# A change to a kernel

A Trainium2 kernel in Tile. Each change is traced through the code before it is run; then its result is given, and at the end why.

## The inputs

From the reference program:

~~~python
D_MODEL = 2048
BATCH = 1
SEQ = 256
DEPTH = 1
N_MIXERS = 3
GRID_W = 64
BRANCH_W = D_MODEL
NORM_EPS = 1e-6
POOL_WINDOWS = (2, 4, 8, 16)
N_POOL_GROUPS = 4
POOL_GROUP_DIM = BRANCH_W // N_POOL_GROUPS
GLA_HEADS = 4
GLA_KEY_W = D_MODEL // 2
GLA_VAL_W = BRANCH_W
GLA_DK = GLA_KEY_W // GLA_HEADS
GLA_DV = GLA_VAL_W // GLA_HEADS
GLA_LOWRANK = 16
GLA_TAU = 16.0
GLA_CHUNK = 64
ATTN_HEAD_DIM = 128
ATTN_HEADS = BRANCH_W // ATTN_HEAD_DIM
ATTN_KV_HEADS = 4
ATTN_GROUP = ATTN_HEADS // ATTN_KV_HEADS
ATTN_Q_W = ATTN_HEADS * ATTN_HEAD_DIM
ATTN_KV_W = ATTN_KV_HEADS * ATTN_HEAD_DIM
ATTN_BLOCK = 128
ROPE_AXIS_DIM = ATTN_HEAD_DIM // 2
ROPE_THETA = 10000.0
DEPTH_2 = 2
CHUNK = 64
N_MIXERS_2 = 2
EPS = 1e-6
A_HEADS = 16
A_HEAD_DIM = 128
A_INNER = A_HEADS * A_HEAD_DIM
CONV_K = 4
B_HEADS = 16
B_HEAD_DIM = 128
B_INNER = B_HEADS * B_HEAD_DIM
LEFT_CHUNKS = 8
BAND = (LEFT_CHUNKS + 1) * CHUNK
REL_CLIP = 256
_drawn_inputs = setup_inputs
def setup_inputs(seed=0):
    out = dict(first_inputs(seed))
    for name, value in second_inputs(seed + 1).items():
        if name != "x":
            out[name + "_2"] = value
    return out
def setup_inputs(seed=0):
    import zlib
    import numpy as np
    out = dict(_drawn_inputs(seed))
    spreads = {}
    factors = {'b_mod': 3.402,
     'norm_w_2': 3.201,
     'a_out_norm_w_2': 5.351,
     'b_q_norm_w_2': 8.0,
     'b_k_norm_w_2': 8.0}
    for name, (base, spread) in spreads.items():
        noise = np.random.default_rng([zlib.crc32(name.encode()), seed]).standard_normal(out[name].shape)
        drawn = base * np.exp(spread * noise) if base else spread * noise
        out[name] = __import__('jax').numpy.asarray(drawn.astype(out[name].dtype))
    for name, factor in factors.items():
        out[name] = (out[name] * factor).astype(out[name].dtype)
    return out
~~~

## The kernel

This version passes the check below. Parts that the changes do not touch are left out, as marked.

~~~python
from collections import deque
from contextlib import ExitStack
import concourse.bass as bass
import concourse.tile as tile
from concourse import mybir
from concourse._compat import with_exitstack
F32 = mybir.dt.float32
F32R = mybir.dt.float32r
I32 = mybir.dt.int32
AF = mybir.ActivationFunctionType
ALU = mybir.AluOpType
PSUM = bass.MemoryType.PSUM
DRAM = bass.MemoryType.DRAM
T = 256
D = 2048
P = 128
NCH = D // P
EPS = 1e-6
HG = 4
NG = 4
RAW = 5
HL = 3
LD = 5
LA = 2
LEAD = 4
BUDGET = 2.5
PRI = 400
@with_exitstack
def kernel_body(
    ctx: ExitStack,
    tc: tile.TileContext,
    x, c, w_mod, b_mod, pool_w_in, pool_w_grp, pool_scale, pool_w_out, final_norm_g,
    norm_w, a_w_in, a_conv_w, a_a_log, a_dt_bias, a_out_norm_w, a_w_out,
# ... lines 34 to 36 left out
):
    nc = tc.nc
    V, S, G, TE = nc.vector, nc.scalar, nc.gpsimd, nc.tensor
    const = ctx.enter_context(tc.tile_pool(name="const", bufs=1))
    wp = ctx.enter_context(tc.tile_pool(name="wp", bufs=1))
    actp = ctx.enter_context(tc.tile_pool(name="actp", bufs=1))
    psA = ctx.enter_context(tc.tile_pool(name="psA", bufs=4, space=PSUM))
    psS = ctx.enter_context(tc.tile_pool(name="psS", bufs=3, space=PSUM))
    psT = ctx.enter_context(tc.tile_pool(name="psT", bufs=1, space=PSUM))
    drp = ctx.enter_context(tc.tile_pool(name="drp", bufs=2, space=DRAM))
    pools = [ExitStack(), ExitStack(), ExitStack()]
    def ct(shape, name, dt=F32):
        return const.tile(shape, dt, name=name)
    def small(shape=None, name="s", dt=F32):
        return psS.tile(shape or [P, 512], dt, name=name, tag="s")
    def acc(name="acc"):
        return psA.tile([P, 512], F32, name=name, tag="acc")
    def rsq(dst, src, shape, nm):
        tmp = const.tile(shape, F32, name=nm, tag=nm)
        V.tensor_scalar(dst.bitcast(I32), src.bitcast(I32), 1, None, op0=ALU.logical_shift_right)
        V.tensor_scalar(dst.bitcast(I32), dst.bitcast(I32), -1.0, float(0x5F3759DF),
                        op0=ALU.mult, op1=ALU.add)
        for _ in range(3):
            V.tensor_tensor(tmp, dst, dst, op=ALU.mult)
            V.scalar_tensor_tensor(tmp, tmp, -0.5, src, op0=ALU.mult, op1=ALU.mult)
            V.scalar_tensor_tensor(dst, tmp, 1.5, dst, op0=ALU.add, op1=ALU.mult)
    def row_bcast(dst, cols):
        ps = small()
        for m in range(2):
            TE.matmul(ps[:, m * P:(m + 1) * P], cols[:, m:m + 1].to_broadcast([P, P]), ident,
                      start=True, stop=True)
        S.copy(dst, ps[:, 0:T])
    first, second = deque(), deque()
    def pump(budget):
        while budget > 0:
            q = first if first else second
            if not q:
                return
            try:
                budget -= next(q[0])
            except StopIteration:
                q.popleft()
    def drain(q):
        while q:
            g = q.popleft()
            for _ in g:
                pass
    act_h = [None] * NCH
    act_l = [None] * NCH
    def split(k, src):
        h = actp.tile([P, T], F32R, name=f"ah{k}", tag=f"ah{k}")
        l = actp.tile([P, T], F32R, name=f"al{k}", tag=f"al{k}")
        S.copy(h, src)
        V.tensor_tensor(l, src, h, op=ALU.subtract)
        act_h[k], act_l[k] = h, l
    def mm3(o, ah, al, bh, bl, start, stop):
        TE.matmul(o, ah, bh, start=start, stop=False)
        TE.matmul(o, ah, bl, start=False, stop=False)
        TE.matmul(o, al, bh, start=False, stop=stop)
    class Half:
        def __init__(self, unit, src, kg, half):
            self.unit, self.src, self.kg, self.half = unit, src, kg, half
        def load(self):
            r0 = self.kg * 512 + self.half * 256
            self.raw = wp.tile([P, 2, 512], F32, name="raw", tag="raw", bufs=RAW)
            nc.sync.dma_start(
                self.raw, self.src[r0:r0 + 256, self.unit.c0:self.unit.c0 + 512].rearrange("(k p) f -> p k f", p=P))
        def prep(self):
            self.hi = wp.tile([P, 2, 512], F32R, name="whi", tag="whi", bufs=HL)
            self.lo = wp.tile([P, 2, 512], F32R, name="wlo", tag="wlo", bufs=HL)
            with tc.high_priority(PRI):
                S.copy(self.hi, self.raw)
                V.tensor_tensor(self.lo, self.raw, self.hi, op=ALU.subtract)
        def mult(self):
            u = self.unit
            u.begin()
            i = u.halves.index(self)
            f, l = i == 0, i == len(u.halves) - 1
            hi, lo = self.hi, self.lo
            if u.kind == "as":
                for m in range(2):
                    ms = slice(m * P, (m + 1) * P)
                    for k in range(2):
                        kk = self.kg * 4 + self.half * 2 + k
                        mm3(u.ps[m], act_h[kk][:, ms], act_l[kk][:, ms], hi[:, k], lo[:, k],
                            f and k == 0, l and k == 1 and u.close)
            else:
                for j in range(4):
                    cs = slice(j * P, (j + 1) * P)
                    for k in range(2):
                        kk = self.kg * 4 + self.half * 2 + k
                        ah, al = u.act(kk) if u.act else (act_h[kk], act_l[kk])
                        mm3(u.ps[j // 2][:, (j % 2) * T:(j % 2 + 1) * T], hi[:, k, cs], lo[:, k, cs], ah, al,
                            f and k == 0 and j % 2 == 0, l and k == 1 and j % 2 == 1)
            if u.after:
                u.after(i)
            if l:
                u.end()
    class Unit:
        def __init__(self, kind, src, c0, kgs, done, before=None, after=None, act=None, close=True):
            self.kind, self.c0, self.done, self.before, self.after = kind, c0, done, before, after
            self.act, self.close = act, close
            self.ps = None
            self.halves = [Half(self, src, kg, h) for kg in kgs for h in range(2)]
        def begin(self):
            if self.ps is None:
                if self.before:
                    self.before()
                self.ps = [acc(), acc()]
        def end(self):
            ps = self.ps
            if self.kind == "ws":
                ps = [p.rearrange("p (a t) -> p a t", a=2) for p in ps]
            first.append(self.done(ps))
    items = []
    def add(u):
        items.extend(u.halves)
    p1 = pools[0].enter_context(tc.tile_pool(name="p1", bufs=1))
    ident = ct([P, P], "ident")
    nc.sync.dma_start(ident, ident_d)
    v1r = p1.tile([P, P], F32, name="v1r")
    v2r = p1.tile([P, P], F32, name="v2r")
    v3r = p1.tile([P, P], F32, name="v3r")
    def rows(ap):
        return ap.rearrange("o (k p) -> (o k) p", p=P)
# ... lines 162 to 166 left out
    cw_rows = a_conv_w.rearrange("o t (k p) -> (o t k) p", p=P)
    nc.gpsimd.dma_start(v2r, cw_rows[0:128])
    nc.gpsimd.dma_start(v3r[0:64], cw_rows[128:192])
    nc.gpsimd.dma_start(v3r[64:65], a_out_norm_w)
    nc.gpsimd.dma_start(v3r[65:66], b_q_norm_w)
    nc.gpsimd.dma_start(v3r[66:67], b_k_norm_w)
    xtok = []
    for m in range(2):
        for hf in range(2):
            xt = wp.tile([P, D // 2], F32, name=f"xtok{m}{hf}", tag=("whi", "wlo")[m], bufs=HL)
            nc.sync.dma_start(xt, x[0, m * P:(m + 1) * P, hf * 1024:(hf + 1) * 1024])
            xtok.append(xt)
    win = p1.tile([P, 2, 4, T], F32, name="win")
    flipm = ct([P, P], "flipm")
    kle = ct([P, P], "kle")
    kgt = ct([P, P], "kgt")
    alog = ct([P, 16], "alog")
    dtb = ct([P, 16], "dtb")
# ... lines 185 to 189 left out
    nc.gpsimd.dma_start(win, win_d)
    ones = ct([P, P], "ones")
    V.memset(ones, 1.0)
    vc1 = ct([P, P], "vc1")
    pv = small()
    TE.transpose(pv[:, 0:128], v1r, ident)
    S.copy(vc1, pv[:, 0:128])
    cT = vc1[:, 0:16]
    bmT = vc1[:, 16:64]
    fgT = vc1[:, 80:96]
    nw0T = vc1[:, 96:112]
    nw1T = vc1[:, 112:128]
    csil = ct([P, 16], "csil")
    th0 = ct([P, 16], "th0")
    S.activation(th0, cT, AF.Tanh, scale=0.5)
    V.tensor_scalar(th0, th0, 0.5, 0.5, op0=ALU.mult, op1=ALU.add)
    V.tensor_tensor(csil, th0, cT, op=ALU.mult)
# ... lines 207 to 211 left out
    V.tensor_tensor(fgnw, fgT, nw0T, op=ALU.mult)
# ... lines 213 to 221 left out
    def late_constants():
        pv2 = small()
        TE.transpose(pv2[:, 0:128], v2r, ident)
        TE.transpose(pv2[:, 128:128 + 67], v3r[0:67], ident[0:67, 0:67])
        S.activation(cwh.rearrange("p a b -> p (a b)"), pv2[:, 0:192], AF.Copy, scale=0.5)
        S.activation(onwh, pv2[:, 192:193], AF.Copy, scale=0.5)
        S.copy(kwc, pv2[:, 194:195])
        V.scalar_tensor_tensor(qkw, pv2[:, 193:194], float(P) ** -0.5, kwc, op0=ALU.mult, op1=ALU.mult)
        V.tensor_copy(kgt_r, kgt)
        V.tensor_copy(ones_r, ones)
        yield 0.6
    ss = ct([P, 2, 2], "ss")
    s0 = ct([P, 2], "s0")
    r0 = ct([P, 2], "r0")
    junk = p1.tile([P, D // 2], F32, name="junk")
    for m in range(2):
        for hf in range(2):
            S.activation(junk, xtok[2 * m + hf], AF.Square, accum_out=ss[:, m, hf:hf + 1])
    V.tensor_tensor(s0, ss[:, :, 0], ss[:, :, 1], op=ALU.add)
    V.tensor_scalar(s0, s0, 1.0 / D, EPS, op0=ALU.mult, op1=ALU.add)
    rsq(r0, s0, [P, 2], "rq2")
    Rb0 = p1.tile([P, T], F32, name="Rb0")
    row_bcast(Rb0, r0)
    res = []
    xn = []
    for k2 in range(NCH // 2):
        ps = small()
        for a in range(2):
            k = 2 * k2 + a
            for m in range(2):
                kc = (k % 8) * P
                TE.transpose(ps[:, a * T + m * P:a * T + (m + 1) * P],
                             xtok[2 * m + k // 8][:, kc:kc + P], ident)
        for a in range(2):
            k = 2 * k2 + a
            r = actp.tile([P, T], F32, name=f"res{k}", tag=f"res{k}")
            S.copy(r, ps[:, a * T:(a + 1) * T])
            res.append(r)
            n_ = p1.tile([P, T], F32, name=f"xn{k}")
            V.tensor_tensor(n_, r, Rb0, op=ALU.mult)
            xn.append(n_)
    sc1 = ct([P, 16], "sc1")
    sh = ct([P, 16], "sh")
    gate = ct([P, 16], "gate")
    def column_sums(a, w):
        ps = small()
        for j in range(w):
            TE.matmul(ps[:, j:j + 1], a[:, j * P:(j + 1) * P], ones[:, 0:1], start=True, stop=True)
        return ps
    def modulate(q):
        def done(a):
            ps = column_sums(a, 8)
            qs = slice(4 * q, 4 * q + 4)
            V.tensor_tensor(sc1[:, qs], ps[:, 4:8], bsc1[:, qs], op=ALU.add)
            V.tensor_tensor(sh[:, qs], ps[:, 0:4], bmT[:, qs], op=ALU.add)
            for k in range(4 * q, 4 * q + 4):
                h = p1.tile([P, T], F32, name="htmp", tag="ytmp", bufs=2)
                V.tensor_scalar(h, xn[k], sc1[:, k:k + 1], sh[:, k:k + 1], op0=ALU.mult, op1=ALU.add)
                split(k, h)
        return done
    def gating(q):
        def done(a):
            ps = column_sums(a, 8)
            qs = slice(8 * q, 8 * q + 8)
            V.tensor_tensor(gate[:, qs], ps[:, 0:8], bmT[:, 32 + 8 * q:40 + 8 * q], op=ALU.add)
        return done
    class Mod:
        def __init__(self, st, kk):
            self.st, self.kk = st, kk
        def load(self):
            self.raw = wp.tile([P, 2, 512], F32, name="raw", tag="raw", bufs=RAW)
            rs = slice(self.kk * P, (self.kk + 1) * P)
            ca, cb = self.st["cols"]
            if cb == ca + 512:
                nc.sync.dma_start(self.raw, w_mod[rs, ca:ca + 1024].rearrange("p (a f) -> p a f", a=2))
            else:
                nc.sync.dma_start(
                    self.raw,
                    w_mod[rs, :].rearrange("p (a f) -> p a f", f=cb - ca)[:, ca // (cb - ca):ca // (cb - ca) + 2,
                                                                         ca % (cb - ca):ca % (cb - ca) + 512])
        def prep(self):
            raw = self.raw.rearrange("p a f -> p (a f)")
            if self.kk == 0:
                self.st["a"] = p1.tile([P, 1024], F32, name="macc", tag="macc", bufs=2)
                V.tensor_scalar(self.st["a"], raw, csil[:, 0:1], None, op0=ALU.mult)
            else:
                V.scalar_tensor_tensor(self.st["a"], raw, csil[:, self.kk:self.kk + 1], self.st["a"],
                                       op0=ALU.mult, op1=ALU.add)
            if self.kk == NCH - 1:
                self.st["done"](self.st["a"])
        def mult(self):
            pass
    mods = []
    for q in range(4):
        st_ = {"cols": (q * 512, 2048 + q * 512), "done": modulate(q)}
        mods += [Mod(st_, kk) for kk in range(NCH)]
    for q in range(2):
        st_ = {"cols": (4096 + q * 1024, 4096 + q * 1024 + 512), "done": gating(q)}
        mods += [Mod(st_, kk) for kk in range(NCH)]
    u_sb = [[None] * 4 for _ in range(2)]
    g_sb = [[None] * 2 for _ in range(4)]
    pooled = {}
    def window(i):
        tiles = []
        for a in range(2):
            ps = small()
            for b in range(2):
                cs = slice((2 * a + b) * P, (2 * a + b + 1) * P)
                o = ps[:, b * T:(b + 1) * T]
                TE.matmul(o, u_sb[0][i][:, cs], win[:, 0, i, :], start=True, stop=False)
                TE.matmul(o[:, 120:T], u_sb[1][i][:, cs], win[:, 1, i, 120:T], start=False, stop=True)
            h = p1.tile([P, 2, T], F32R, name="plh", tag="plh", bufs=4)
            l = p1.tile([P, 2, T], F32R, name="pll", tag="pll", bufs=4)
            psv = ps.rearrange("p (b t) -> p b t", b=2)
            S.copy(h, psv)
            V.tensor_tensor(l, psv, h, op=ALU.subtract)
            tiles.append((h, l))
            yield 0.6
        pooled[i] = tiles
    def u_done(q, n):
        def done(pss):
            for m in range(2):
                if q == 0:
                    u_sb[m][n] = p1.tile([P, 512], F32, name=f"u{m}{n}")
                    S.copy(u_sb[m][n], pss[m])
                else:
                    V.tensor_tensor(u_sb[m][n], pss[m], u_sb[m][n], op=ALU.add)
                    yield 0.6
            if q == 3:
                yield from window(n)
        return done
    def g_done(q, n):
        def done(pss):
            for a in range(2):
                if q == 0:
                    g_sb[n][a] = p1.tile([P, 2, T], F32, name=f"g{n}{a}")
                    S.copy(g_sb[n][a], pss[a])
                else:
                    V.tensor_tensor(g_sb[n][a], pss[a], g_sb[n][a], op=ALU.add)
                    yield 0.6
                if q == 3:
                    gt_ = p1.tile([P, 2, T], F32, name="gth", tag="gth", bufs=2)
                    S.activation(gt_, g_sb[n][a], AF.Tanh, scale=0.5)
                    V.scalar_tensor_tensor(g_sb[n][a], gt_, 1.0, g_sb[n][a], op0=ALU.add, op1=ALU.mult)
                    yield 0.6
        return done
    def mix_done(i):
        def done(pss):
            for j in range(4):
                kk = 4 * i + j
                y = p1.tile([P, T], F32, name="ytmp", tag="ytmp", bufs=2)
                V.scalar_tensor_tensor(y, pss[j // 2][:, j % 2], psc_h[:, kk:kk + 1], g_sb[i][j // 2][:, j % 2],
                                       op0=ALU.mult, op1=ALU.mult)
                split(kk, y)
                yield 0.7
        return done
    def mix_act(i):
        def act(k):
            h, l = pooled[i][k // 2]
            return h[:, k % 2], l[:, k % 2]
        return act
    def all_first():
        drain(first)
# ... lines 385 to 391 left out
    def stats(st, k, src, rhs, start, stop):
        sq = actp.tile([P, T], F32, name="sq", tag="sq", bufs=2)
        S.activation(sq, src, AF.Square)
        n = rhs.shape[1]
        for m in range(2):
            TE.matmul(st[:, m * n:(m + 1) * n], sq[:, m * P:(m + 1) * P], rhs,
                      start=start and m == 0, stop=stop and m == 1)
    sums = {}
    def p3_done(n):
        def done(pss):
            if n == 0:
                sums[0] = psT.tile([P, 512], F32, name="st", tag="st")
            for j in range(4):
                k = 4 * n + j
                V.scalar_tensor_tensor(res[k], pss[j // 2][:, j % 2], gate[:, k:k + 1], res[k],
                                       op0=ALU.mult, op1=ALU.add)
                stats(sums[0], k, res[k], fg2[:, k], k == 0, k == NCH - 1)
                yield 0.4
        return done
    def scaled_split(k, src, col):
        t = actp.tile([P, T], F32, name="atmp", tag="sq", bufs=2)
        V.tensor_scalar(t, src, col, None, op0=ALU.mult)
        split(k, t)
    def p3_after(i):
        if i == 0:
            drain(first)
        for k in (2 * i, 2 * i + 1):
            if k < 12:
                scaled_split(k, res[k], fgnw[:, k:k + 1])
# ... lines 421 to 440 left out
    def token_norms():
        st = sums[0]
        V.tensor_scalar(ms, st[:, 0:4].rearrange("p (m n) -> p m n", n=2), 1.0 / D, None, op0=ALU.mult)
        V.tensor_scalar(t1, ms[:, :, 0], EPS, None, op0=ALU.add)
        V.scalar_tensor_tensor(t2, t1, EPS, ms[:, :, 1], op0=ALU.mult, op1=ALU.add)
        rsq(r2, t2, [P, 2], "rq2")
        row_bcast(Rb, r2)
        rsq(r1, t1, [P, 2], "rq2")
    class Ab:
        def load(self):
            self.raw = wp.tile([P, NCH, 32], F32, name="wab", tag="raw", bufs=RAW)
            nc.sync.dma_start(self.raw, a_w_in[:, 8192:8224].rearrange("(k p) f -> p k f", p=P))
        def prep(self):
            self.hi = wp.tile([P, 608], F32R, name="wabh", tag="whi", bufs=HL)
            self.lo = wp.tile([P, 608], F32R, name="wabl", tag="wlo", bufs=HL)
            for t in (self.hi, self.lo):
                V.tensor_copy(t[:, 512:608], zpad)
            f = self.raw.rearrange("p k f -> p (k f)")
            S.copy(self.hi[:, 0:512], f)
            V.tensor_tensor(self.lo[:, 0:512], f, self.hi[:, 0:512], op=ALU.subtract)
        def mult(self):
            drain(first)
            for k in range(12, NCH):
                scaled_split(k, res[k], fgnw[:, k:k + 1])
            ps = acc()
            for k in range(NCH):
                cs = slice(k * 32, k * 32 + P)
                mm3(ps[:, 0:T], self.hi[:, cs], self.lo[:, cs], act_h[k], act_l[k], k == 0, k == NCH - 1)
            token_norms()
            first.append(self.done(ps))
        def done(self, ps):
            pools[0].close()
            wk["p"] = pools[1].enter_context(tc.tile_pool(name="wk", bufs=1))
            oraw.extend(gt([P, T], f"oraw{k}") for k in range(NCH))
            delta_setup()
            V.tensor_tensor(abT, ps[0:32, 0:T], Rb[0:32], op=ALU.mult)
            yield 0.4
            p2 = small()
            for m in range(2):
                TE.transpose(p2[:, m * 32:(m + 1) * 32], abT[:, m * P:(m + 1) * P], ident[0:32, 0:32])
            S.copy(ab, p2[:, 0:64].rearrange("p (m f) -> p m f", m=2))
            gx, ge, gz, gw, gp = gxt
            V.tensor_tensor(gx, ab[:, :, 0:16], dtb[:, None, :].to_broadcast(sh3), op=ALU.add)
            S.activation(ge, gx, AF.Abs)
            S.activation(ge, ge, AF.Exp, scale=-1.0)
            V.tensor_scalar(gw, ge, 2.0, None, op0=ALU.add)
            V.reciprocal(gw, gw)
            V.tensor_tensor(gz, ge, gw, op=ALU.mult)
            V.tensor_tensor(gw, gz, gz, op=ALU.mult)
            yield 0.5
            V.tensor_scalar(gp, gw, 1.0 / 15.0, None, op0=ALU.mult)
            for cc in (13, 11, 9, 7, 5, 3):
                V.scalar_tensor_tensor(gp, gp, 1.0 / cc, gw, op0=ALU.add, op1=ALU.mult)
            V.scalar_tensor_tensor(gp, gp, 1.0, gz, op0=ALU.add, op1=ALU.mult)
            V.tensor_scalar(gx, gx, 0.0, None, op0=ALU.max)
            V.scalar_tensor_tensor(gx, gp, 2.0, gx, op0=ALU.mult, op1=ALU.add)
            yield 1.0
            S.activation(alog, alog, AF.Exp)
            V.scalar_tensor_tensor(gd, gx, -1.0, alog[:, None, :].to_broadcast(sh3), op0=ALU.mult, op1=ALU.mult)
            V.tensor_copy(gdh, gd)
            V.tensor_tensor(gdl, gd, gdh, op=ALU.subtract)
            S.activation(beta, ab[:, :, 16:32], AF.Tanh, scale=0.5)
            V.tensor_scalar(beta, beta, 0.5, 0.5, op0=ALU.mult, op1=ALU.add)
            pge = small()
            TE.matmul(pge[:, 0:16], kgt, gd[:, 0, :], start=True, stop=True)
            S.copy(gend, pge[:, 0:16])
            yield 0.6
            second.append(decays(0))
            second.append(decays(1))
# ... lines 510 to 512 left out
    def gt(shape, name, bufs=1, dt=F32):
        return wk["p"].tile(shape, dt, name=name, tag=name, bufs=bufs)
    def delta_setup():
        wk["XT"] = gt([P, 16, P], "XTp")
        wk["PX"] = gt([P, 8, 64], "PX")
        G.memset(wk["XT"], 0.0)
        G.memset(wk["PX"], 0.0)
        wk["pre"] = [gt([P, T + 3], f"pre{i}") for i in range(4)]
        for i in range(4):
            G.memset(wk["pre"][i][:, 0:3], 0.0)
# ... lines 523 to 529 left out
    LT = {}
# ... lines 531 to 534 left out
    def decays(g):
        d = gt([P, HG, 3, P], f"dec{g % 2}")
        hs = slice(4 * g, 4 * g + 4)
        for b in range(2):
            gl = []
            for nm, src in (("h", gdh), ("l", gdl)):
                t = gt([P, HG, P], f"gl{nm}", 1, F32R)
                G.tensor_tensor(t, kle_b, src[:, b, hs].unsqueeze(2).to_broadcast([P, HG, P]), op=ALU.mult)
                gl.append(t.rearrange("p a c -> p (a c)"))
            if b == 1:
                ps = small(name="pdx")
                TE.matmul(ps, ones_r, gl[0], start=True, stop=False)
                TE.matmul(ps, ones_r, gl[1], start=False, stop=True)
                for h in range(HG):
                    S.activation(d[:, h, 1, :], ps[:, h * P:(h + 1) * P], AF.Exp,
                                 bias=gend[:, 4 * g + h:4 * g + h + 1])
                yield 0.3
            ps = small(name="pd")
            TE.matmul(ps, kgt_r, gl[0], start=True, stop=False)
            TE.matmul(ps, kgt_r, gl[1], start=False, stop=True)
            S.activation(d[:, :, 2 * b, :], ps.rearrange("p (a c) -> p a c", a=HG), AF.Exp)
            G.affine_select(out=d[:, :, 2 * b, :], in_=d[:, :, 2 * b, :], pattern=[[0, HG], [1, P]],
                            compare_op=ALU.is_ge, fill=0.0, base=0, channel_multiplier=-1)
            yield 0.3
        dec[g] = d
    def conv_silu(dst, pss, ch0):
        pres = wk["pre"]
        for j in range(HG):
            V.tensor_tensor(pres[j][:, 3:], pss[j // 2][:, j % 2], Rb, op=ALU.mult)
            yield 0.35
        for j in range(HG):
            ch = ch0 + j
            cv = gt([P, T], "cv", 2)
            S.activation(cv, pres[j][:, 0:T], AF.Copy, scale=cwh[:, 0, ch:ch + 1])
            for i in range(1, 4):
                V.scalar_tensor_tensor(cv, pres[j][:, i:i + T], cwh[:, i, ch:ch + 1], cv,
                                       op0=ALU.mult, op1=ALU.add)
            yield 1.2
            th = gt([P, T], "cth", 2)
            S.activation(th, cv, AF.Tanh)
            V.scalar_tensor_tensor(dst[:, j], th, 1.0, cv, op0=ALU.add, op1=ALU.mult)
            yield 0.35
    def k_done(g):
        def done(pss):
            if g % 2 == 0:
                LT[g // 2] = gt([P, 8, 2, P], "LT")
                M10[g // 2] = gt([P, 8, P], "M10")
                nk[g // 2] = gt([P, 2, 8], "nk", 2)
                gam[g // 2] = gt([P, 2, 8], "gam", 2)
            kT[g] = gt([P, HG, T], f"kT{g % 2}")
            yield from conv_silu(kT[g], pss, 16 + 4 * g)
            second.append(keys(g))
            if g % 2 == 1:
                second.append(inverse(g // 2))
        return done
    def keys(g):
        pr, o = g // 2, 4 * (g % 2)
        n2 = gt([P, 2, HG], "n2")
        rk = gt([P, 2, HG], "rk")
        ng = gt([P, 2, HG], "ng")
        jk = gt([P, P], "jk")
        for h in range(HG):
            ps = small(name="pkk")
            TE.matmul(ps[:, 0:T], kT[g][:, h, 0:P], kT[g][:, h, :], start=True, stop=True)
            TE.matmul(ps[:, T:T + P], kT[g][:, h, P:T], kT[g][:, h, P:T], start=True, stop=True)
            for b in range(2):
                V.scalar_tensor_tensor(jk, ps[:, 2 * b * P:(2 * b + 1) * P], 1.0, ident, op0=ALU.mult, op1=ALU.mult,
                                       accum_out=n2[:, b, h:h + 1])
            for b in range(2):
                V.tensor_tensor(LT[pr][:, o + h, b], ps[:, 2 * b * P:(2 * b + 1) * P], dec[g][:, h, 2 * b],
                                op=ALU.mult)
            V.tensor_tensor(M10[pr][:, o + h], ps[:, P:T], dec[g][:, h, 1], op=ALU.mult)
            yield 1.0
        os_ = slice(o, o + HG)
        V.tensor_scalar(n2, n2, EPS, None, op0=ALU.add)
        rsq(rk, n2, [P, 2, HG], "rq8")
        yield 1.0
        V.tensor_tensor(nk[pr][:, :, os_], n2, rk, op=ALU.mult)
        V.tensor_tensor(rk, rk, rk, op=ALU.mult)
        V.tensor_tensor(gam[pr][:, :, os_], rk, beta[:, :, 4 * g:4 * g + 4], op=ALU.mult)
        V.tensor_scalar(ng, gam[pr][:, :, os_], -1.0, None, op0=ALU.mult)
        for h in range(HG):
            for b in range(2):
                V.tensor_scalar(LT[pr][:, o + h, b], LT[pr][:, o + h, b], ng[:, b, h:h + 1], None, op0=ALU.mult)
            yield 0.4
    def inverse(pr):
        L = LT[pr]
        NB = 64
        dl = drp.tile([8, 2, 4, 32, 32], F32, name="dl", tag="dl")
        for i in range(4):
            sl = slice(32 * i, 32 * i + 32)
            nc.gpsimd.dma_start(dl[:, :, i].rearrange("h b s c -> s h b c"), L[sl, :, :, sl])
        Lf = gt([NB, 32, 32], "Lf")
        nc.gpsimd.dma_start(Lf, dl.rearrange("h b i s c -> (h b i) s c"))
        Xf = gt([NB, 32, 32], "Xf")
        tmp = gt([NB, 256], "P1")
        G.memset(Xf, 0.0)
        G.memset(Xf.rearrange("p a b -> p (a b)")[:, 0::33], 1.0)
        for j in range(31):
            n, w = 31 - j, j + 1
            tv = tmp[:, 0:n * w].rearrange("p (n w) -> p n w", w=w)
            V.tensor_tensor(tv, Lf[:, j, j + 1:].unsqueeze(2).to_broadcast([NB, n, w]),
                            Xf[:, j, 0:w].unsqueeze(1).to_broadcast([NB, n, w]), op=ALU.mult)
            V.tensor_tensor(Xf[:, j + 1:, 0:w], Xf[:, j + 1:, 0:w], tv, op=ALU.add)
            yield 0.8
        dx = drp.tile([8, 2, 4, 32, 32], F32, name="dx", tag="dx")
        nc.gpsimd.dma_start(dx.rearrange("h b i c s -> (h b i) c s"), Xf)
        Xc = gt([P, 16, 32], "Xc")
        for i in range(4):
            nc.gpsimd.dma_start(Xc[32 * i:32 * i + 32], dx[:, :, i].rearrange("h b c s -> c (h b) s"))
        XT = wk["XT"]
        LTv = L.rearrange("p h b c -> p (h b) c")
        for i in range(4):
            sl = slice(32 * i, 32 * i + 32)
            V.transpose(out=XT[sl, :, sl], in_=Xc[sl])
            yield 0.7
        for hf in range(2):
            yield from doubling(XT[:, 8 * hf:8 * hf + 8], Xc[:, 8 * hf:8 * hf + 8], LTv[:, 8 * hf:8 * hf + 8])
    def doubling(XT, Xc, LTv):
        PX = wk["PX"]
        for i in range(2):
            sl = slice(32 * i, 32 * i + 32)
            G.tensor_copy(PX[sl, :, sl], Xc[sl])
        pp = small(name="pp")
        P1 = gt([P, 8, 32], "P1")
        for a in range(2):
            s0_, s1_ = slice(64 * a, 64 * a + 32), slice(64 * a + 32, 64 * a + 64)
            for q in range(8):
                TE.matmul(pp[s1_, q * 32:q * 32 + 32], LTv[s0_, q, s1_], Xc[s0_, q], start=True, stop=True)
            S.copy(P1[s1_], pp[s1_, 0:256].rearrange("p (q c) -> p q c", q=8))
        yield 0.2
        pq = small(name="pq")
# ... lines 667 to 685 left out
    def q_done(g):
        def done(pss):
            qT[g] = gt([P, HG, T], "qT")
            yield from conv_silu(qT[g], pss, 4 * g)
            second.append(queries(g))
        return done
# ... lines 692 to 708 left out
    def v_done(g):
        def done(pss):
            vT[g] = gt([P, HG, T], "vT")
            yield from conv_silu(vT[g], pss, 32 + 4 * g)
            second.append(values(g))
        return done
    def values(g):
        rv[g] = []
        for b in range(2):
            ps = small(name="pvt")
            for h in range(HG):
                TE.transpose(ps[:, h * P:(h + 1) * P], vT[g][:, h, b * P:(b + 1) * P], ident)
            t = gt([P, HG, P], f"r{b}", 1)
            for h in range(HG):
                S.activation(t[:, h], ps[:, h * P:(h + 1) * P], AF.Copy,
                             scale=nk[g // 2][:, b, 4 * (g % 2) + h:4 * (g % 2) + h + 1])
            rv[g].append(t)
            yield 0.3
    def z_done(g):
        def done(pss):
            sz = gt([P, HG, T], "sz", 1)
            for j in range(HG):
                zt = gt([P, T], "cv", 2)
                V.tensor_tensor(zt, pss[j // 2][:, j % 2], Rb, op=ALU.mult)
                th = gt([P, T], "cth", 2)
                S.activation(th, zt, AF.Tanh, scale=0.5)
                V.scalar_tensor_tensor(sz[:, j], th, 1.0, zt, op0=ALU.add, op1=ALU.mult)
                yield 0.7
            szT[g] = sz
            second.append(solve(g))
            if g == 1:
                second.append(decays(2))
                second.append(decays(3))
        return done
    def solve(g):
        pr, o = g // 2, 4 * (g % 2)
        r, sz, QT = rv[g], szT[g], dec[g]
        XT = wk["XT"]
        w = []
        for b in range(2):
            if b == 1:
                ps = small(name="pm")
                for h in range(HG):
                    TE.matmul(ps[:, h * P:(h + 1) * P], M10[pr][:, o + h], w[0][:, h], start=True, stop=True)
                V.tensor_tensor(r[1], r[1], ps.rearrange("p (h c) -> p h c", h=HG), op=ALU.subtract)
                yield 0.6
            ps = small(name="py")
            for h in range(HG):
                TE.matmul(ps[:, h * P:(h + 1) * P], XT[:, 2 * (o + h) + b, :], r[b][:, h], start=True, stop=True)
            t = gt([P, HG, P], f"w{b}", 1)
            for h in range(HG):
                S.activation(t[:, h], ps[:, h * P:(h + 1) * P], AF.Copy, scale=gam[pr][:, b, o + h:o + h + 1])
            w.append(t)
            yield 0.3
        so = gt([P, 2, HG], "so")
        fo = gt([P, 2, HG], "fo")
        jk = gt([P, P], "jk")
        pos = []
        for b in range(2):
            ps = small(name="po")
            for h in range(HG):
                oo = ps[:, h * P:(h + 1) * P]
                if b == 0:
                    TE.matmul(oo, QT[:, h, 0], w[0][:, h], start=True, stop=True)
                else:
                    TE.matmul(oo, QT[:, h, 1], w[0][:, h], start=True, stop=False)
                    TE.matmul(oo, QT[:, h, 2], w[1][:, h], start=False, stop=True)
            ot = gt([P, HG, P], f"r{b}", 1)
            S.copy(ot, ps.rearrange("p (h c) -> p h c", h=HG))
            for h in range(HG):
                S.activation(jk, ot[:, h], AF.Square, accum_out=so[:, b, h:h + 1])
            pos.append(ot)
            yield 0.3
        V.scalar_tensor_tensor(so, so, 1.0 / P, qe[g], op0=ALU.mult, op1=ALU.add)
        rsq(fo, so, [P, 2, HG], "rq8")
        yield 1.0
        for b in range(2):
            for h in range(HG):
                S.activation(pos[b][:, h], pos[b][:, h], AF.Copy, scale=fo[:, b, h:h + 1])
        for hp in range(2):
            ps = small(name="pot")
            for h2 in range(2):
                for b in range(2):
                    TE.transpose(ps[:, h2 * T + b * P:h2 * T + (b + 1) * P], pos[b][:, 2 * hp + h2], ident)
            for h2 in range(2):
                h = 2 * hp + h2
                V.scalar_tensor_tensor(oraw[4 * g + h], ps[:, h2 * T:(h2 + 1) * T], onwh[:, 0:1], sz[:, h],
                                       op0=ALU.mult, op1=ALU.mult)
            yield 0.8
    def next_split(i):
        for k in (2 * i, 2 * i + 1):
            if k < 12:
                split(k, oraw[k])
    KGS = [0, 1, 2, 3]
    for pr in range(2):
# ... lines 804 to 809 left out
    R1b = const.tile([P, T], F32, name="R1b", tag="Rbx")
    def residual_1():
        row_bcast(R1b, r1)
        yield 0.1
        for k in range(NCH):
            V.scalar_tensor_tensor(res[k], res[k], fgT[:, k:k + 1], R1b, op0=ALU.mult, op1=ALU.mult)
            yield 0.4
    def p5a_before():
        for _ in residual_1():
            pass
    def p5a_done(n):
        def done(pss):
            for j in range(4):
                k = 4 * n + j
                V.tensor_tensor(res[k], pss[j // 2][:, j % 2], res[k], op=ALU.add)
                yield 0.4
        return done
    def p5b_before():
        drain(first)
        drain(second)
        for k in range(12, 16):
            split(k, oraw[k])
        pools[1].close()
        sums[1] = psT.tile([P, 512], F32, name="st2", tag="st")
    def p5b_done(n):
        def done(pss):
            for j in range(4):
                k = 4 * n + j
                V.tensor_tensor(res[k], pss[j // 2][:, j % 2], res[k], op=ALU.add)
                stats(sums[1], k, res[k], ones[:, 0:1], k == 0, k == NCH - 1)
                scaled_split(k, res[k], nw1T[:, k:k + 1])
                yield 0.8
        return done
# ... lines 843 to 848 left out
    Rb3 = const.tile([P, T], F32, name="Rb3", tag="Rbx")
    def att(shape, name, bufs=1, dt=F32):
        return wk["p"].tile(shape, dt, name=name, tag=name, bufs=bufs)
    def p6_before():
        drain(first)
        wk["p"] = pools[2].enter_context(tc.tile_pool(name="ap", bufs=1))
        oraw[:] = [att([P, T], f"oraw{k}") for k in range(NCH)]
    def p6_norms():
        V.tensor_scalar(e1, sums[1][:, 0:2], 1.0 / D, EPS, op0=ALU.mult, op1=ALU.add)
        rsq(r3, e1, [P, 2], "rq2")
        V.tensor_scalar(e1, e1, EPS, None, op0=ALU.mult)
        row_bcast(Rb3, r3)
    def norm_rows(pss, name):
# ... lines 862 to 879 left out
        wk[name] = outs
    def to_feat(toks, dst, scale, flip=False):
        for hp in range(2):
            ps = small(name="ptr")
# ... lines 884 to 895 left out
    def load_bias(g):
        t = att([P, HG, 384], "bias", 2)
        off = 4 * g * 513
        nc.sync.dma_start(t[:, :, 0:P], bass.AP(b_rel_rev.tensor, off + 129, [[1, P], [513, HG], [1, P]]))
        nc.sync.dma_start(t[:, :, P:384], bass.AP(b_rel_rev.tensor, off + 1, [[1, P], [513, HG], [1, T]]))
        V.memset(t[64:P, :, 64:P], -1e30)
        V.memset(t[64:P, :, 320:384], -1e30)
        biasT[g] = t
    def ak_done(g):
        def done(pss):
            if g == 0:
                p6_norms()
            load_bias(g)
            yield from norm_rows(pss, "ktok")
            kT[g] = att([P, HG, T], "kTa", 2)
            yield from to_feat(wk["ktok"], kT[g], 1.0)
        return done
    def aq_done(g):
        def done(pss):
            yield from norm_rows(pss, "qtok")
            qT[g] = att([P, HG, T], "qTa", 2)
            yield from to_feat(wk["qtok"], qT[g], qkw[:, 0:1], flip=True)
            second.append(scores(g))
        return done
    def scores(g):
        probs[g] = []
        bias = biasT[g]
# ... lines 923 to 947 left out
    def av_done(g):
        def done(pss):
            vtok[g] = []
            for m in range(2):
                t = att([P, HG, P], "vt", 4)
                S.activation(t, pss[m].rearrange("p (h c) -> p h c", h=HG), AF.Copy, scale=r3[:, m:m + 1])
                vtok[g].append(t)
                yield 0.1
        return done
    def az_done(g):
        def done(pss):
            sz = att([P, HG, T], "sza", 1)
            for j in range(HG):
                zt = att([P, T], "zta", 2)
                V.scalar_tensor_tensor(zt, pss[j // 2][:, j % 2], 0.5, Rb3, op0=ALU.mult, op1=ALU.mult)
                th = att([P, T], "tha", 2)
                S.activation(th, zt, AF.Tanh)
                V.scalar_tensor_tensor(sz[:, j], th, 1.0, zt, op0=ALU.add, op1=ALU.mult)
                yield 0.8
            szT[g] = sz
            second.append(mix_values(g))
# ... lines 969 to 983 left out
    def p7a_after(u):
        def after(i):
            if i == len(u.halves) - 1:
                for m in range(2):
                    for j in range(4):
                        TE.matmul(u.ps[m][:, j * P:(j + 1) * P], res[u.c0 // P + j][:, m * P:(m + 1) * P], ident,
                                  start=False, stop=j == 3)
        return after
    def p7a_done(n):
        def done(pss):
            for m in range(2):
                t = att([P, 512], f"part{n}{m}")
                S.copy(t, pss[m])
                part[n, m] = t
                yield 0.1
        return done
    def p7b_before():
        drain(first)
        drain(second)
        for k in range(12, 16):
            split(k, oraw[k])
    def p7b_done(n):
        def done(pss):
            for m in range(2):
                t = part[n, m]
                V.tensor_tensor(t, pss[m], t, op=ALU.add)
                nc.sync.dma_start(out[0, m * P:(m + 1) * P, n * 512:(n + 1) * 512], t)
                yield 0.6
        return done
    for n in range(4):
        u = Unit("as", b_w_out, n * 512, [0, 1, 2], p7a_done(n), close=False)
        u.after = p7a_after(u)
        add(u)
    for n in range(4):
        add(Unit("as", b_w_out, n * 512, [3], p7b_done(n), before=p7b_before if n == 0 else None))
    lead = NCH + LEAD
    order = mods[:lead]
    rest = mods[lead:]
    for it in items:
        order.append(it)
        if rest:
            order.append(rest.pop(0))
    second.append(late_constants())
    n = len(order)
    for i in range(n + LA):
        if i < n:
            if i == 0:
                for j in range(min(LD, n)):
                    order[j].load()
            elif i + LD - 1 < n:
                order[i + LD - 1].load()
            order[i].prep()
        if i >= LA:
            it = order[i - LA]
            it.mult()
            if not isinstance(it, Mod):
                pump(BUDGET)
    drain(first)
    drain(second)
    pools[2].close()
_INS = ['x', 'c', 'w_mod', 'b_mod', 'pool_w_in', 'pool_w_grp', 'pool_scale', 'pool_w_out', 'final_norm_g',
        'norm_w_2', 'a_w_in_2', 'a_conv_w_2', 'a_a_log_2', 'a_dt_bias_2', 'a_out_norm_w_2', 'a_w_out_2',
        'b_w_in_2', 'b_q_norm_w_2', 'b_k_norm_w_2', 'b_rel_bias_2', 'b_w_out_2']
_LEAD = {'w_mod', 'pool_w_in', 'pool_w_grp', 'pool_w_out', 'a_w_in_2', 'a_w_out_2', 'b_w_in_2', 'b_w_out_2',
         'b_rel_bias_2'}
def _constants(np):
    ident = np.eye(P, dtype=np.float32)
    win = np.zeros((4, T, T), np.float32)
    for i, w in enumerate((2, 4, 8, 16)):
# ... lines 1053 to 1056 left out
    win = np.ascontiguousarray(win.reshape(4, 2, P, T).transpose(2, 1, 0, 3))
    kk = np.arange(P)
    kle = (kk[:, None] <= kk[None, :]).astype(np.float32)
    kgt = (kk[:, None] > kk[None, :]).astype(np.float32)
    return {'ident': ident, 'flip': np.ascontiguousarray(ident[::-1]), 'win': win, 'kle': kle, 'kgt': kgt}
def _build(inputs):
    import numpy as np
    import concourse.bacc as bacc
    nc = bacc.Bacc("TRN2", target_bir_lowering=False, num_devices=1)
    arrays, args = {}, []
    def put(name, a):
        arrays[f"in_{name}_dram"] = a
        args.append(nc.dram_tensor(f"in_{name}_dram", a.shape, mybir.dt.from_np(a.dtype), kind="ExternalInput").ap())
# ... lines 1070 to 1078 left out
    args.append(nc.dram_tensor("out_0_dram", (1, T, D), F32, kind="ExternalOutput").ap())
    with tile.TileContext(nc, schedule_with_timeline_sim=True) as tc:
        kernel_body(tc, *args)
    return nc, arrays
def kernel(**inputs):
    from concourse.bass_utils import run_bass_kernel_spmd as _run
    nc, arrays = _build(inputs)
    r = _run(nc, [arrays], core_ids=[0])
    return r.results[0]["out_0_dram"]
~~~

## The check

Each version is built for the chip and then run in the instruction-level simulator with its race detector on. The run must end, and the outputs must be finite and agree with the reference within bounds. A version can fail by a data race, a semaphore race, a deadlock, NaN or inf, wrong values, a read of memory that it has not written, or a refusal by the build. The simulator fills memory that was never written with NaN and refuses most reads of bytes that still belong to an earlier tile. Tile gives a tile its slot at its first write; tiles of one tag take their slots in the order in which the code first writes them, while other ready work may be reordered; a deadlock over slots is found when the kernel is built.

## Change 1, to the kernel above

~~~diff
--- before.py
+++ after.py
@@ -24,6 +24,10 @@
 LA = 2
 LEAD = 4
 BUDGET = 2.5
+BUDGET3 = 1.0
+MPE = 8
+GATE = 24
+XAT = 6
 PRI = 400
 @with_exitstack
 def kernel_body(
@@ -66,16 +70,20 @@
             TE.matmul(ps[:, m * P:(m + 1) * P], cols[:, m:m + 1].to_broadcast([P, P]), ident,
                       start=True, stop=True)
         S.copy(dst, ps[:, 0:T])
-    first, second = deque(), deque()
-    def pump(budget):
+    first, second, third = deque(), deque(), deque()
+    def spend(budget, *queues):
         while budget > 0:
-            q = first if first else second
-            if not q:
-                return
+            q = next((q for q in queues if q), None)
+            if q is None:
+                return budget
             try:
                 budget -= next(q[0])
             except StopIteration:
                 q.popleft()
+        return 0
+    def pump():
+        left = spend(BUDGET3, third)
+        spend(BUDGET + left, first, second)
     def drain(q):
         while q:
             g = q.popleft()
@@ -170,12 +178,6 @@
     nc.gpsimd.dma_start(v3r[64:65], a_out_norm_w)
     nc.gpsimd.dma_start(v3r[65:66], b_q_norm_w)
     nc.gpsimd.dma_start(v3r[66:67], b_k_norm_w)
-    xtok = []
-    for m in range(2):
-        for hf in range(2):
-            xt = wp.tile([P, D // 2], F32, name=f"xtok{m}{hf}", tag=("whi", "wlo")[m], bufs=HL)
-            nc.sync.dma_start(xt, x[0, m * P:(m + 1) * P, hf * 1024:(hf + 1) * 1024])
-            xtok.append(xt)
     win = p1.tile([P, 2, 4, T], F32, name="win")
     flipm = ct([P, P], "flipm")
     kle = ct([P, P], "kle")
@@ -234,54 +236,69 @@
     s0 = ct([P, 2], "s0")
     r0 = ct([P, 2], "r0")
     junk = p1.tile([P, D // 2], F32, name="junk")
-    for m in range(2):
-        for hf in range(2):
-            S.activation(junk, xtok[2 * m + hf], AF.Square, accum_out=ss[:, m, hf:hf + 1])
-    V.tensor_tensor(s0, ss[:, :, 0], ss[:, :, 1], op=ALU.add)
-    V.tensor_scalar(s0, s0, 1.0 / D, EPS, op0=ALU.mult, op1=ALU.add)
-    rsq(r0, s0, [P, 2], "rq2")
-    Rb0 = p1.tile([P, T], F32, name="Rb0")
-    row_bcast(Rb0, r0)
     res = []
     xn = []
-    for k2 in range(NCH // 2):
-        ps = small()
-        for a in range(2):
-            k = 2 * k2 + a
+    class Input:
+        def load(self):
+            self.x = []
             for m in range(2):
-                kc = (k % 8) * P
-                TE.transpose(ps[:, a * T + m * P:a * T + (m + 1) * P],
-                             xtok[2 * m + k // 8][:, kc:kc + P], ident)
-        for a in range(2):
-            k = 2 * k2 + a
-            r = actp.tile([P, T], F32, name=f"res{k}", tag=f"res{k}")
-            S.copy(r, ps[:, a * T:(a + 1) * T])
-            res.append(r)
-            n_ = p1.tile([P, T], F32, name=f"xn{k}")
-            V.tensor_tensor(n_, r, Rb0, op=ALU.mult)
-            xn.append(n_)
+                for hf in range(2):
+                    xt = wp.tile([P, D // 2], F32, name=f"xtok{m}{hf}", tag=("whi", "wlo")[m], bufs=HL)
+                    nc.sync.dma_start(xt, x[0, m * P:(m + 1) * P, hf * 1024:(hf + 1) * 1024])
+                    self.x.append(xt)
+        def mult(self):
+            pass
+        def prep(self):
+            xtok = self.x
+            for m in range(2):
+                for hf in range(2):
+                    S.activation(junk, xtok[2 * m + hf], AF.Square, accum_out=ss[:, m, hf:hf + 1])
+            V.tensor_tensor(s0, ss[:, :, 0], ss[:, :, 1], op=ALU.add)
+            V.tensor_scalar(s0, s0, 1.0 / D, EPS, op0=ALU.mult, op1=ALU.add)
+            rsq(r0, s0, [P, 2], "rq2")
+            Rb0 = p1.tile([P, T], F32, name="Rb0")
+            row_bcast(Rb0, r0)
+            for k2 in range(NCH // 2):
+                ps = small()
+                for a in range(2):
+                    k = 2 * k2 + a
+                    for m in range(2):
+                        kc = (k % 8) * P
+                        TE.transpose(ps[:, a * T + m * P:a * T + (m + 1) * P],
+                                     xtok[2 * m + k // 8][:, kc:kc + P], ident)
+                for a in range(2):
+                    k = 2 * k2 + a
+                    r = actp.tile([P, T], F32, name=f"res{k}", tag=f"res{k}")
+                    S.copy(r, ps[:, a * T:(a + 1) * T])
+                    res.append(r)
+                    n_ = p1.tile([P, T], F32, name=f"xn{k}")
+                    V.tensor_tensor(n_, r, Rb0, op=ALU.mult)
+                    xn.append(n_)
     sc1 = ct([P, 16], "sc1")
     sh = ct([P, 16], "sh")
     gate = ct([P, 16], "gate")
-    def column_sums(a, w):
-        ps = small()
-        for j in range(w):
-            TE.matmul(ps[:, j:j + 1], a[:, j * P:(j + 1) * P], ones[:, 0:1], start=True, stop=True)
+    def column_sums(st):
+        a, ps = st["a"], st.get("ps")
+        begun = ps is not None
+        if not begun:
+            ps = small()
+        for j in range(8):
+            TE.matmul(ps[:, j:j + 1], a[:, j * P:(j + 1) * P], ones[:, 0:1], start=not begun and j == 0, stop=j == 7)
         return ps
     def modulate(q):
         def done(a):
-            ps = column_sums(a, 8)
+            ps = column_sums(a)
             qs = slice(4 * q, 4 * q + 4)
             V.tensor_tensor(sc1[:, qs], ps[:, 4:8], bsc1[:, qs], op=ALU.add)
             V.tensor_tensor(sh[:, qs], ps[:, 0:4], bmT[:, qs], op=ALU.add)
             for k in range(4 * q, 4 * q + 4):
                 h = p1.tile([P, T], F32, name="htmp", tag="ytmp", bufs=2)
-                V.tensor_scalar(h, xn[k], sc1[:, k:k + 1], sh[:, k:k + 1], op0=ALU.mult, op1=ALU.add)
+                S.activation(h, xn[k], AF.Identity, bias=sh[:, k:k + 1], scale=sc1[:, k:k + 1])
                 split(k, h)
         return done
     def gating(q):
         def done(a):
-            ps = column_sums(a, 8)
+            ps = column_sums(a)
             qs = slice(8 * q, 8 * q + 8)
             V.tensor_tensor(gate[:, qs], ps[:, 0:8], bmT[:, 32 + 8 * q:40 + 8 * q], op=ALU.add)
         return done
@@ -301,22 +318,28 @@
                                                                          ca % (cb - ca):ca % (cb - ca) + 512])
         def prep(self):
             raw = self.raw.rearrange("p a f -> p (a f)")
-            if self.kk == 0:
+            if self.kk % 2 == 1 and self.kk < self.st["pe"]:
+                if "ps" not in self.st:
+                    self.st["ps"] = psT.tile([P, 512], F32, name="pm", tag="st")
+                for j in range(8):
+                    TE.matmul(self.st["ps"][:, j:j + 1], raw[:, j * P:(j + 1) * P], csil[:, self.kk:self.kk + 1],
+                              start=self.kk == 1 and j == 0, stop=False)
+            elif self.kk == 0:
                 self.st["a"] = p1.tile([P, 1024], F32, name="macc", tag="macc", bufs=2)
                 V.tensor_scalar(self.st["a"], raw, csil[:, 0:1], None, op0=ALU.mult)
             else:
                 V.scalar_tensor_tensor(self.st["a"], raw, csil[:, self.kk:self.kk + 1], self.st["a"],
                                        op0=ALU.mult, op1=ALU.add)
             if self.kk == NCH - 1:
-                self.st["done"](self.st["a"])
+                self.st["done"](self.st)
         def mult(self):
             pass
     mods = []
     for q in range(4):
-        st_ = {"cols": (q * 512, 2048 + q * 512), "done": modulate(q)}
+        st_ = {"cols": (q * 512, 2048 + q * 512), "done": modulate(q), "pe": MPE if q == 0 else 0}
         mods += [Mod(st_, kk) for kk in range(NCH)]
     for q in range(2):
-        st_ = {"cols": (4096 + q * 1024, 4096 + q * 1024 + 512), "done": gating(q)}
+        st_ = {"cols": (4096 + q * 1024, 4096 + q * 1024 + 512), "done": gating(q), "pe": 0}
         mods += [Mod(st_, kk) for kk in range(NCH)]
     u_sb = [[None] * 4 for _ in range(2)]
     g_sb = [[None] * 2 for _ in range(4)]
@@ -584,8 +607,6 @@
             kT[g] = gt([P, HG, T], f"kT{g % 2}")
             yield from conv_silu(kT[g], pss, 16 + 4 * g)
             second.append(keys(g))
-            if g % 2 == 1:
-                second.append(inverse(g // 2))
         return done
     def keys(g):
         pr, o = g // 2, 4 * (g % 2)
@@ -615,8 +636,10 @@
         V.tensor_scalar(ng, gam[pr][:, :, os_], -1.0, None, op0=ALU.mult)
         for h in range(HG):
             for b in range(2):
-                V.tensor_scalar(LT[pr][:, o + h, b], LT[pr][:, o + h, b], ng[:, b, h:h + 1], None, op0=ALU.mult)
-            yield 0.4
+                S.activation(LT[pr][:, o + h, b], LT[pr][:, o + h, b], AF.Copy, scale=ng[:, b, h:h + 1])
+            yield 0.1
+        if g % 2 == 1:
+            third.append(inverse(pr))
     def inverse(pr):
         L = LT[pr]
         NB = 64
@@ -636,7 +659,7 @@
             V.tensor_tensor(tv, Lf[:, j, j + 1:].unsqueeze(2).to_broadcast([NB, n, w]),
                             Xf[:, j, 0:w].unsqueeze(1).to_broadcast([NB, n, w]), op=ALU.mult)
             V.tensor_tensor(Xf[:, j + 1:, 0:w], Xf[:, j + 1:, 0:w], tv, op=ALU.add)
-            yield 0.8
+            yield 0.5
         dx = drp.tile([8, 2, 4, 32, 32], F32, name="dx", tag="dx")
         nc.gpsimd.dma_start(dx.rearrange("h b i c s -> (h b i) c s"), Xf)
         Xc = gt([P, 16, 32], "Xc")
@@ -741,6 +764,7 @@
                 second.append(decays(3))
         return done
     def solve(g):
+        drain(third)
         pr, o = g // 2, 4 * (g % 2)
         r, sz, QT = rv[g], szT[g], dec[g]
         XT = wk["XT"]
@@ -1016,13 +1040,17 @@
         add(u)
     for n in range(4):
         add(Unit("as", b_w_out, n * 512, [3], p7b_done(n), before=p7b_before if n == 0 else None))
+    scale_shift, gates = mods[:4 * NCH], mods[4 * NCH:]
     lead = NCH + LEAD
-    order = mods[:lead]
-    rest = mods[lead:]
-    for it in items:
+    order = scale_shift[:lead]
+    order.insert(XAT, Input())
+    rest = scale_shift[lead:]
+    for i, it in enumerate(items):
         order.append(it)
         if rest:
             order.append(rest.pop(0))
+        elif gates and i >= 4 * NCH - GATE:
+            order.append(gates.pop(0))
     second.append(late_constants())
     n = len(order)
     for i in range(n + LA):
@@ -1036,8 +1064,8 @@
         if i >= LA:
             it = order[i - LA]
             it.mult()
-            if not isinstance(it, Mod):
-                pump(BUDGET)
+            if not isinstance(it, (Mod, Input)):
+                pump()
     drain(first)
     drain(second)
     pools[2].close()
~~~

### Trace

**Step 1, the hunks.**
- Constants: BUDGET3=1.0, MPE=8, GATE=24, XAT=6.
- A queue `third`. `pump()` spends 1.0 there, then 2.5 plus the remainder on `first`, `second`.
- The x loads, norm and transposes move into `Input` (tags whi, wlo, res, xn, psS "s").
- `column_sums` takes `st`, starts only at j==0, and may continue a given PSUM tile.
- `modulate` computes h on ScalarE with Identity.
- `Mod.prep`: for q==0, odd kk below 8 go to TensorE into psT tag "st".
- `keys` scales LT on ScalarE and appends `inverse` to `third`. `k_done` no longer appends it.
- `inverse` yields 0.5. `solve` begins with `drain(third)`.
- `order`: `Input` at index 6, gates split off.

**Step 2, is `Input` ready before its readers?** Loads 0..4 go out at i=0, order[5] at i=1, and order[6], which is `Input`, at i=2. Its prep is at i=6. Indices 0..5 hold kk 0..5, and kk=6 sits at 7. The first reader of `xn` is `modulate(0)`, at kk=15, index 16. The list has 20 mods plus `Input`, so item 0 is at index 21 and its mult at i=23. `act_h[0..3]` come from index 16. `res` and `xn` are appended in k order, so `xn[k]` keeps its meaning. `x`, `r0`, `ss`, `junk` are closure names that `prep` does not assign. Closed.

**Step 3, slots of whi and wlo.** `Input.load` takes two slots of each, with HL=3. The next user is the first half at index 21, which takes the third; the second half needs an xtok released. The release waits for the transposes, which need x, `ident` and psS slots, and no later half. Does `high_priority(PRI)` invert this? First writes of a tag keep code order, and the xtok DMA writes come first at i=2. They wait on nothing but DMA. `raw` still has at most five tiles in flight, since `Input` uses none. No cycle.

**Step 4, the TensorE share of the modulation.** At kk=1, `TE.matmul(ps[:, j:j+1], raw[:, j*P:(j+1)*P], csil[:, 1:2], start=... j == 0, stop=False)`. Column j gets sum over p of raw[p, jP+m]·csil[p,1], which is what ones would give over a scaled accumulator. kk=1,3,5,7 go this way. kk=0,2,4,6 and 8..15 go into `a`, and kk=0 creates it. Every kk counts once. For q≥1 `pe` is 0, so kk=1 falls to the final `else`, since `1 < 0` is false. Operands are fp32 SBUF, output fp32 PSUM; legal.

**Step 5, the written bits.** The start at kk=1, j=0 clears the whole bank's bits over the four quadrants written, as the Trainium skill's page on PSUM states. Columns 1..7 then find clear bits and overwrite; at kk=3,5,7 they add. `column_sums` is `begun`, so it uses no start and adds `a`'s sums. Without `begun`, j=0 starts and 1..7 overwrite. Could column 1 pass column 0's start? Both write one bank of one tile, where Tile keeps two TensorE instructions in queue order, and column 0 comes first in the code. Column 0 of kk=3 is held behind column 0 of kk=1 by their overlap. Stale bits of an earlier tile are cleared by that start. Closed by `start=self.kk == 1 and j == 0`.

Columns 0..6 never carry stop. The Trainium skill says last_mm has no observable effect on hardware, so on a chip the values read are complete after the j=7 matmul.

**Step 6, the psT slot.** bufs=1. "pm" is written from kk=1 and last read in `modulate(0)` at index 16. `sums[0]` is first written in `p3_done(0)`, far later, and `st2` after that. Only q=0 makes a "pm", so there is no second one. Banks: 4+3+1=8, unchanged.

**Step 7, `modulate` on ScalarE.** `S.activation(h, xn[k], AF.Identity, bias=sh[...], scale=sc1[...])` gives scale·x+bias with both operands [P,1] fp32, which the ScalarE page allows. `sc1` and `sh` are written just above on VectorE; Tile tracks the reads. Same value up to rounding.

**Step 8, gates.** `rest` has 44 mods, used at items 0..43. Gates need i≥64−24=40, already true at i=44, so 32 gates go with items 44..75. The former list of 76 also ended at item 75. So gate columns keep their place against the items, and `p3_done` reads them no earlier. The list is not left with unserved gates.

**Step 9, does `inverse(0)` finish before its LT slot is reused?** LT has bufs=1. `LT[1]` is allocated in `k_done(2)` but first written in `keys(2)`. `keys(2)` needs `dec[2]`, made by `decays(2)`, which `z_done(1)` appends after `solve(1)`. `second` is FIFO, and `solve(0)` is queued earlier still and starts with `drain(third)`. So inverse(0) is fully emitted before `keys(2)`. The unit order of lines 804 to 809 is left out, but the `dec[2]` dependence in the earlier code implies it. Closed by `drain(third)`.

**Step 10, is LT complete when `inverse` reads it?** The append is after the scaling loop of `keys(g)` for odd g. `keys(g-1)` went before it in FIFO. The in-place ScalarE Copy with `scale=ng` reads `ng` from VectorE, tracked. So all eight heads are scaled. `gam` and `nk` are set earlier in the same generator.

**Step 11, interleaving of `third` with `second`.** Tags of inverse (Lf, Xf, P1, Xc, PX) are absent from the printed `values`, `keys`, `decays` and `z_done`; `queries` and part of `doubling` are left out. XT has one buffer: inverse(1) starts after keys(3), behind solve(0) and solve(1) in FIFO, so its writes follow their reads; solve(2) drains it before reading. Shared psS: the printed part of `doubling` reads `pp` before its yield, and `values` holds no tile across a yield, so slots circulate. A generator in `third` is never running when `solve` drains it.

**Step 12, pacing.** Does `first` or `second` fall behind, so that sz, qT or kT slots are overtaken? `first, second` still get at least 2.5 per item, 3.5 when `third` is empty, and the long inverse no longer sits in `second`. So `solve` is emitted no later than before. `next_split` reads `oraw` no earlier against its writer. `late_constants` runs sooner, before p1 closes.

**Step 13, the end.** `p5b_before` drains `second`, whose solves drain `third`, before `pools[1].close()`. No inverse remains at the final drains.

**Step 14, weighing.** No fault followed from any step. The riskiest new access is inverse(0) reading LT beside the tasks of `second`, closed by `drain(third)` at the head of `solve`. Next is the shared start in one bank, closed by the j==0 start with clear bits for the rest. Some risk stays in the unseen parts of `doubling` and `queries`, over psS slots. The forecast is a pass.

Verdict before the run: it passes the check (chance of passing: 84 in 100).

### Result

The version passed the check.

## Why change 1 passed

A near version read memory that it had not written, or went out of bounds:

~~~text
RuntimeError: Attempt to read data for sbuf tensor LT_4518 (id: 783) accessed memory that's potentially conflicting with
  - u12_587 (line 368, id: 168)
  - u03_633 (line 368, id: 177)
~~~

From that version to this one:

~~~diff
--- before.py
+++ after.py
@@ -608,6 +608,4 @@
             yield from conv_silu(kT[g], pss, 16 + 4 * g)
             second.append(keys(g))
-            if g % 2 == 1:
-                third.append(inverse(g // 2))
         return done
     def keys(g):
@@ -641,4 +639,6 @@
                 S.activation(LT[pr][:, o + h, b], LT[pr][:, o + h, b], AF.Copy, scale=ng[:, b, h:h + 1])
             yield 0.1
+        if g % 2 == 1:
+            third.append(inverse(pr))
     def inverse(pr):
         L = LT[pr]
~~~

The place most likely to break is the hand-over of `inverse` to its own queue. While it sat in `second`, FIFO order put it behind `keys(g)`. `pump()` now serves `third` before `first` and `second`, so that protection is gone. This version replaces it by program order: `third.append(inverse(pr))` stands at the end of `keys(g)`, after the loop that scales `LT[pr]` by `ng`, and only for odd g. `keys(g-1)` is ahead of it in `second`, so all eight heads are written before the copy of `L[sl, :, :, sl]` to `dl` is emitted. At the other end, `drain(third)` in `solve` keeps the readers of `XT` behind the inverse.

The near version appended `inverse(g // 2)` to `third` in `k_done`, right after `second.append(keys(g))`. The next `pump()` could start it while `keys(g)` still waited. The message fits: a read of `LT_4518` meets bytes of `u12_587` and `u03_633`, tiles of `p1`, which `pools[0].close()` had released before the `wk` pool opened. The message does not name the reading instruction; the `nc.gpsimd.dma_start` from `L` is the likely one. The deciding rule comes from the code (queue order is emission order, and Tile tracks dependencies in it) and from the stated check on bytes of an earlier tile.

On a chip. No chip run of this version is shown, and a pass in the simulator leaves that open.

The trace in hindsight. The forecast was right. Step 10 decided it: "The append is after the scaling loop of `keys(g)` for odd g", with `keys(g-1)` ahead in FIFO, hence eight heads. Step 9 closes the opposite end, the reuse of `LT`, by `drain(third)`. One clause proves false, without effect on the verdict: step 12 says that `late_constants` runs sooner. Before and after the change it is the head of `second`, `first` is still empty after item 0, and the first `pump` emits its whole body, so it keeps its place against the items. The recounts agree: `Input` prepared at i=6, kk=15 at index 16, item 0 at index 21, 32 gates beside items 44 to 75. The final step ranks `inverse(0)` reading LT as the riskiest access but names `drain(third)`; the line that guards the first read is the one in step 10. Steps 9, 11 and 12 leaned partly on left-out lines (unit order, `queries`, part of `doubling`, pacing of `oraw`); the pass settles those doubts for the simulator only.

To carry over. When a generator moves from a FIFO queue to one served earlier, list the producers that FIFO order put before it, and check that its append now comes after their last write is emitted.
